# A change to a kernel

A Trainium2 kernel in raw Bass. Each change is traced through the code before it is run; then its result is given, and at the end why.

## The inputs

From the reference program:

~~~python
D_MODEL = 2048
BATCH = 1
SEQ = 256
DEPTH = 1
GMLP_WIDTH = 1024
GMLP_GROUPS = 8
GMLP_GROUP_DIM = GMLP_WIDTH // GMLP_GROUPS
CHUNK = 128
ATTN_HEADS = 8
HEAD_DIM = 128
ATTN_WIDTH = ATTN_HEADS * HEAD_DIM
Q_LORA_RANK = 512
IDX_HEADS = 16
IDX_HEAD_DIM = 64
IDX_ROPE_DIM = 32
INDEX_TOPK = 256
QUERY_BLOCK = 128
ROPE_THETA = 10000.0
FFN_HIDDEN = -(-8 * D_MODEL // (3 * 256)) * 256
N_MOD = 6
NORM_EPS = 1e-6
COL_UV = 0
COL_QLAT = COL_UV + 2 * GMLP_WIDTH
COL_K = COL_QLAT + Q_LORA_RANK
COL_V = COL_K + ATTN_WIDTH
COL_KIDX = COL_V + ATTN_WIDTH
COL_IDXW = COL_KIDX + IDX_HEAD_DIM
COL_GATE = COL_IDXW + IDX_HEADS
IN_COLS = COL_GATE + 2 * D_MODEL
DEPTH_2 = 2
N_A_LAYERS = DEPTH_2 // 2
N_B_LAYERS = DEPTH_2 - N_A_LAYERS
RMS_EPS = 1e-6
E_A = D_MODEL
POOL_WINDOWS = (2, 4, 8, 16)
N_POOL_GROUPS = len(POOL_WINDOWS)
POOL_GROUP_DIM = E_A // N_POOL_GROUPS
HEADS_PER_GROUP = D_MODEL // HEAD_DIM
DILATED_PAIRS = ((128, 1), (512, 4), (2048, 16))
NEG_INF = -1e30
def setup_inputs(seed=0):
    out = dict(first_inputs(seed))
    for name, value in second_inputs(seed + 1).items():
        if name != "x":
            out[name + "_2"] = value
    return out
def setup_inputs(seed=0):
    import zlib
    import numpy as np
    out = dict(_drawn_inputs(seed))
    spreads = {}
    factors = {'gmlp_ln_b': 8.0, 'kidx_ln_b': 5.438, 'norm_kv_2': 3.58, 'norm_b_2': 3.432}
    for name, (base, spread) in spreads.items():
        noise = np.random.default_rng([zlib.crc32(name.encode()), seed]).standard_normal(out[name].shape)
        drawn = base * np.exp(spread * noise) if base else spread * noise
        out[name] = __import__('jax').numpy.asarray(drawn.astype(out[name].dtype))
    for name, factor in factors.items():
        out[name] = (out[name] * factor).astype(out[name].dtype)
    return out
~~~

## The kernel

This version passes the check below. Parts that the changes do not touch are left out, as marked.

~~~python
from contextlib import ExitStack, contextmanager
import numpy as np
import concourse.bass as bass
from concourse import mybir
F32 = mybir.dt.float32
F32R = mybir.dt.float32r
BF16 = mybir.dt.bfloat16
ALU = mybir.AluOpType
ACT = mybir.ActivationFunctionType
AX_X = mybir.AxisListType.X
P = 128
TT = 2
T = TT * P
D = 2048
KD = D // P
N = 512
UNIT = 1024
RING = 4
GW = 1024
HEADS1, HEADS2, HD = 8, 16, 128
# ... lines 21 to 26 left out
NG = 3
# ... lines 28 to 44 left out
Q_HEADS = 4
Q_TILES = HEADS2 // Q_HEADS * NG
# ... lines 47 to 53 left out
HALF_TILES = KD // 2
# ... lines 55 to 81 left out
START_SLOTS, LATE_SLOTS = 6, 4
# ... lines 83 to 85 left out
LATE_SUMS = [LATE[b * KD + KD - 1] + 3 * half for b in range(LATE_WIDE) for half in range(2)]
# ... lines 87 to 94 left out
TILES_BEFORE_OUT_A = TILES_BEFORE_DOWN + 4 + 8
TILES_BEFORE_OUT_B = TILES_BEFORE_OUT_A + 4 + 8 + Q_TILES + 4
TURNED_BEFORE_FFN = 2 + KD // 2 + 2 * 4
KX_COPIED = KD // 2 + 1
# ... lines 99 to 111 stand in the diff
    def at(self, name, div=1):
        n = self.n.get(name, 0) // div
        step = self.steps.get(name, 0)
        if self.turn is None or not step:
            return n
        assert step % div == 0
        return self.turn * (step // div) + n
    def up(self, name, k=1, div=1):
        self.n[name] = self.n.get(name, 0) + k
        return self.at(name, div)
# ... lines 122 to 125 left out
    def loop(self, engine, turns, **steps):
        first = dict(self.n)
        self.steps = steps
        with engine.Fori(0, turns) as turn:
            self.turn = turn
            yield turn
        self.turn, self.steps = None, {}
        done = {k: v - first.get(k, 0) for k, v in self.n.items() if v != first.get(k, 0)}
        assert done == steps, (done, steps)
        for k, s in steps.items():
            self.n[k] = first.get(k, 0) + turns * s
def two_blocks(nc, x_in, fm_in, row_in, table_in, mask1_in, mask2_in, pool_in, ws_in, kidx_in,
               wa, wb, wc, out):
    with ExitStack() as ctx:
        def sem(name):
            return ctx.enter_context(nc.semaphore(name))
        top = [nc.sbuf_base + 127 & ~127]
        def sb(name, shape, dt=F32, at=None):
            size = int(np.prod(shape[1:])) * (2 if dt == BF16 else 4)
            if at is None:
                at = top[0] + 31 & ~31
                top[0] = at + size
            return nc.alloc_sbuf_tensor_at(name, shape, dt, offset=at)
        raw = sb("raw", [P, RING, UNIT])
# ... lines 150 to 154 left out
        tok = sb("tok", [P, 2, TT, N])
# ... lines 156 to 162 left out
        ropeC = sb("ropeC", [P, TT, HD])
        ropeS = sb("ropeS", [P, TT, HD])
# ... lines 165 to 180 left out
        h_at = top[0]
        Hh = sb("Hh", [P, KD, T], F32R)
        Hl = sb("Hl", [P, KD, T], F32R)
        free = top[0]
        KB = 1024
# ... lines 186 to 231 left out
        late_raw = [sb(f"late_raw{i}", [P, UNIT], at=at) for i, at in enumerate(
            (q_at, q_at + 4 * KB, x_at, x_at + 8 * KB))]
        hidh = sb("hidh", [P, FK, T], F32R, at=free)
        hidl = sb("hidl", [P, FK, T], F32R, at=free + FK * T * 4)
        macc_end = sb("macc_end", [P, UNIT], at=free + 2 * FK * T * 4)
        fmix = sb("fmix", [P, TT, D], at=h_at)
        gm2 = sb("gm2", [P, D], at=h_at + 16 * KB)
        zh = sb("zh", [P, KD, T], F32R, at=free)
        zl = sb("zl", [P, KD, T], F32R, at=free + 16 * KB)
        hbh = sb("hbh", [P, KD, T], F32R, at=free + 32 * KB)
        hbl = sb("hbl", [P, KD, T], F32R, at=free + 48 * KB)
        top[0] = free + 64 * KB
        u = sb("u", [P, TT, N])
        ph = sb("ph", [P, 4, T], F32R)
        pl = sb("pl", [P, 4, T], F32R)
# ... lines 247 to 253 stand in the diff
        top[0] = free + 64 * KB
# ... lines 255 to 261 stand in the diff
            end1, top[0], free + 2 * FK * T * 4 + UNIT * 4, nc.sbuf_usable_end)
        acc = ctx.enter_context(nc.psum_tensor("acc", [P, 4, N], F32))
        tb = ctx.enter_context(nc.psum_tensor("tb", [P, 4, N], F32))
# ... lines 265 to 285 left out
        acc_free = [sem(f"acc_free{i}") for i in range(4)]
        tb_free = [sem(f"tb_free{i}") for i in range(4)]
        tok_ready = sem("tok_ready")
# ... lines 289 to 294 stand in the diff
        hid_split = sem("hid_split")
        u_turned = sem("u_turned")
        u_taken = sem("u_taken")
# ... lines 298 to 321 left out
        s_ready = sem("s_ready")
# ... lines 323 to 325 left out
        o_ready = sem("o_ready")
# ... lines 327 to 361 left out
        blocks_out = sgt[:].rearrange("p a (j m) -> p (a j) m", j=2)
# ... lines 363 to 367 left out
        def _(sp):
            sp.dma_start(fm[:], fm_in).then_inc(fm_loaded, 16)
            c = Counts()
            def load(src):
# ... lines 372 to 377 left out
                sp.dma_start(raw[:, s, 0:src.shape[-1]], src).then_inc(raw_loaded[s], 16)
# ... lines 379 to 426 left out
        def _(pool):
# ... lines 428 to 454 left out
            for n in range(FT):
                pool.wait_ge(hid_blocks, n + 1)
                for i in range(4):
# ... lines 458 to 463 stand in the diff
            def split(units, n_wide=UNIT):
                for _ in range(units):
                    n = 4 * 80 if c.n.get("unit", 0) in NARROW else n_wide
                    c.up("raw", MODS.get(c.n.get("unit", 0), 0))
                    r, s = c.slot("raw", RING), c.slot("unit", RING)
                    act.wait_ge(raw_loaded[r], c.at("raw", RING) * 16 + 16)
                    c.up("raw")
                    act.wait_ge(unit_used, c.at("unit") + 1)
                    act.activation(hi[:, s, 0:n], raw[:, r, 0:n], ACT.Copy).then_inc(hi_ready, 1)
                    c.up("unit")
            def split_to(unit, n=UNIT):
                split(unit - c.n.get("unit", 0), n)
# ... lines 476 to 493 left out
            def copy_tile(dst, k):
                for b in range(2):
                    act.wait_ge(tr_copy, c.up("copy"))
                    act.activation(dst[:, cols(k + 2 * b, 2), :], tb[:, b, :].rearrange("p (k t) -> p k t", k=2),
                                   ACT.Copy).then_inc(tb_free[b], 1)
            def read_out(dst_of, pair, func=ACT.Copy, scaled=False):
                for tt in range(TT):
                    ins = act.activation(dst_of(tt), acc[:, 2 * pair + tt, :], func,
                                         scale=rstd[:, tt:tt + 1] if scaled else 1.0)
                    ins.then_inc(acc_free[2 * pair + tt], 1)
# ... lines 504 to 517 left out
            def store_gate(i):
                act.wait_ge(row_ready, c.up("row"))
                act.activation(gate_row[:], tb[0:KD, 2, 0:P], ACT.Copy).then_inc(row_copied, 1)
                act.wait_ge(row_copied, i + 1)
                act.sem_inc(tb_free[2], 1)
# ... lines 523 to 535 left out
            def put_by(part):
                finished(4 if part == 0 else 2 + 2 * part + 1)
                for tt in range(TT):
                    b = 2 * (part % 2) + tt
                    act.activation(part_at(part, tt), acc[:, b, :], ACT.Copy).then_inc(acc_free[b], 1)
# ... lines 541 to 543 left out
            def scale_first():
# ... lines 545 to 548 left out
                act.activation(Hh[:, 0:2, :], xnT[:, 0:2, :], ACT.Copy).then_inc(in_hi, 1)
# ... lines 550 to 554 left out
            def scale_in(q):
# ... lines 556 to 560 left out
                act.activation(Hh[:, 4 * q:4 * q + 4, :], xnT[:, 4 * q:4 * q + 4, :], ACT.Copy).then_inc(in_hi, 1)
# ... lines 562 to 570 left out
            for n in (slice(0, D // 2), slice(D // 2, D)):
                for tt in range(TT):
                    act.activation(xn[:, tt, n], x[:, tt, n], ACT.Copy, scale=rstd[:, tt:tt + 1]).then_inc(start_normed, 1)
            for k in range(KD // 2):
                act.wait_ge(tr_copy, c.up("copy"))
                act.activation(xnT[:, 2 * k:2 * k + 2, :], tb[:, k % 3, :].rearrange("p (k t) -> p k t", k=2), ACT.Copy)\
                    .then_inc(tb_free[k % 3], 1)
            for b in range(3):
                act.wait_ge(tb_free[b], 1 + len(range(b, KD // 2, 3)))
# ... lines 580 to 613 left out
            act.activation(kxT[0:80, :], tb[0:80, 2, 0:T], ACT.Copy).then_inc(tb_free[2], 1)
            split_to(K3B)
            act.wait_ge(tr_copy, c.up("copy"))
            act.activation(kx[:], tb[:, 2, 0:TT * 80].rearrange("p (t n) -> p t n", t=TT), ACT.Copy).then_inc(tb_free[2], 1)
# ... lines 618 to 633 left out
            act.wait_ge(tr_copy, c.up("copy"))
            act.activation(kT2[0:64, 0, :], tb[0:64, 2, 0:T], ACT.Copy)
            act.activation(kT2[64:128, 1, :], tb[64:128, 2, 0:T], ACT.Copy).then_inc(tb_free[2], 1)
# ... lines 637 to 658 left out
            for upto in range(GATES0 + 10, MERGE0 + 6):
# ... lines 660 to 669 left out
                if since_turn == 0 and 0 <= turn_of < HEADS1:
                    act.wait_ge(tr_copy, c.up("copy"))
                    act.activation(pt1[:], tb[:, 1, 0:384], ACT.Copy).then_inc(tb_free[1], 1)
# ... lines 673 to 709 left out
            act.wait_ge(half_done, c.up("half"))
# ... lines 711 to 749 left out
            def hidden_hi(n, turned):
                act.wait_ge(hid_turned, turned)
                for tt in range(TT):
                    act.activation(hidh[:, cols(n * 4, 4), tt * P:(tt + 1) * P].rearrange("p k (i t) -> p k i t", i=4),
                                   turned_half(tt), ACT.Copy).then_inc(hid_hi, 1)
# ... lines 755 to 780 left out
            for tt in range(TT):
                if tt == 0:
                    act.wait_ge(half_done, c.up("half"))
# ... lines 784 to 800 left out
            for kt in range(2):
                act.wait_ge(tr_split, c.up("split"))
                act.activation(Hh[:, kt, :], tb[:, kt, 0:T], ACT.Copy, scale=vec("norm_a", kt)).then_inc(first_normed, 1)
# ... lines 804 to 836 left out
            with c.loop(act, 2, unit=16, raw=16, split=4, acc0=1, acc1=1) as i:
                for e in range(2):
                    split(7)
                    n = c.up(f"acc{e}")
                    for tt in range(TT):
                        act.wait_ge(acc_free[2 * e + tt], n + 1)
                        act.activation(x[:, tt, cols((i * 2 + e) * N, N)], tok[:, e, tt, :], ACT.Copy)
                        ins = act.activation(junk[:, tt, :], tok[:, e, tt, :], ACT.Square, accum_out=ssqp[:, tt, cols(i * 2 + e, 1)])
# ... lines 845 to 849 left out
                        take_hi(hbh, k, b, lambda j: vec("norm_b", k + j))
                        if b == 0:
                            split(1)
# ... lines 853 to 873 stand in the diff
                    act.wait_ge(att_ready, c.up("att"))
                    ins = act.activation(att2[:, at], att2[:, at], ACT.Exp, bias=nmax[:, tt:tt + 1],
                                         accum_out=esum[:, tt:tt + 1])
                ins.then_inc(exp_ready, 1)
            def take_keys(head):
                split_to(SCORES_AT[head] + 3 + 4)
                act.wait_ge(tr_copy, c.up("copy"))
                act.activation(pt2[:], tb[:, 3, 0:384], ACT.Copy).then_inc(tb_free[3], 1)
            def gate(i):
# ... lines 883 to 922 stand in the diff
            gate(3)
            take_hi_tile(Hh, 12)
            act.wait_ge(s_ready, HEADS1 + HEADS2)
            act.wait_ge(s_ready, HEADS1 + HEADS2)
            for i in range(2):
                act.dma_start(nf[:, i * GW:(i + 1) * GW], row_in[2 + i].partition_broadcast(P)).then_inc(row_loaded, 16)
            c.n["acc0"] = c.n["acc1"] = TILES_BEFORE_OUT_B // 2
# ... lines 930 to 953 left out
        def _(dve):
            c = Counts()
            def chain(ins):
                ins.then_inc(dve_chain, 1)
                dve.wait_ge(dve_chain, c.up("chain"))
            def split(units, n_wide=UNIT):
                for _ in range(units):
                    n = 4 * 80 if c.n.get("unit", 0) in NARROW else n_wide
                    if c.n.get("unit", 0) in TAKES:
                        add_up_block()
                    for q, kt in START_AT.get(c.n.get("unit", 0), ()):
                        start_unit(q, kt)
                    if c.n.get("unit", 0) in LATE:
                        late_unit(LATE.index(c.n["unit"]))
                    r, s = c.slot("raw", RING), c.slot("unit", RING)
                    dve.wait_ge(hi_ready, c.up("unit"))
                    dve.tensor_tensor(lo[:, s, 0:n], raw[:, r, 0:n], hi[:, s, 0:n].bitcast(F32), ALU.subtract)\
                        .then_inc(unit_split, 1)
                    c.up("raw")
            def split_to(unit, n=UNIT):
                split(unit - c.n.get("unit", 0), n)
            def tile_done(ahead=RING):
                dve.wait_ge(unit_used, c.at("unit") + (RING - ahead))
            def late_unit(i):
# ... lines 978 to 992 left out
                else:
                    s = c.slot("raw", RING)
                    dve.wait_ge(raw_loaded[s], c.at("raw", RING) * 16 + 16)
# ... lines 996 to 1013 left out
            def gated_gain(gate, gain):
                dve.tensor_tensor(fG[:], modfm[:, gate:gate + KD], vec(gain, 0, KD), ALU.mult).then_inc(gate_ready, 1)
# ... lines 1016 to 1026 left out
            def base_of(tt):
                chain(dve.tensor_reduce(ssq[:, tt], ssqp[:, tt, 0:3], AX_X, ALU.add))
# ... lines 1029 to 1031 left out
            def sum_squares(parts=4):
                chain(dve.tensor_reduce(ssq[:], ssqp[:, :, 0:parts], AX_X, ALU.add))
            def layer_norm_stats(src, chunks):
                for tt in range(TT):
                    for i, chunk in enumerate(chunks):
                        ins = dve.bn_stats(stats[:, tt, i, :], src(tt, chunk))
                chain(ins)
                for tt in range(TT):
                    ins = dve.bn_aggr(mv[:, tt, :], stats[:, tt, 0:len(chunks), :])
                chain(ins)
# ... lines 1042 to 1048 stand in the diff
                for tt in range(TT):
                    at, tmp, o = h4(src(tt) if src else acc[:, 2 * pair + tt, 0:width]), h4(sgt[:, tt, 0:width]), h4(dst(tt))
                    ins = dve.tensor_tensor(tmp[:, :, 0:half], at[:, :, half:rot], spread(sin[:, tt, 0:half]), ALU.mult)
                    if tt == 1:
                        chain(ins)
                    dve.tensor_tensor(tmp[:, :, half:rot], at[:, :, 0:half], spread(sin[:, tt, half:rot]), ALU.mult)
                    ins = dve.tensor_tensor(o[:, :, 0:rot], at[:, :, 0:rot], spread(cos[:, tt, 0:rot]), ALU.mult)
                    if rot < dim:
                        ins = dve.tensor_copy(o[:, :, rot:dim], at[:, :, rot:dim])
                    if src is None:
                        ins.then_inc(acc_free[2 * pair + tt], 1)
                for tt in range(TT):
                    tmp, o = h4(sgt[:, tt, 0:width]), h4(dst(tt))
# ... lines 1062 to 1068 stand in the diff
                                            src_hi[:, cols(k, 2), :].bitcast(F32), ALU.subtract)
                else:
                    for j in range(2):
                        ins = dve.scalar_tensor_tensor(dst[:, cols(k + j, 1), :], tb[:, b:b + 1, j * T:(j + 1) * T], gain(j),
                                                       src_hi[:, cols(k + j, 1), :].bitcast(F32), ALU.mult, ALU.subtract)
                if last:
                    ins.then_inc(tb_free[b], 1)
            def take_lo_tile(dst, src_hi, k, gain=None, banks=(0, 1)):
                for i, b in enumerate(banks):
                    dve.wait_ge(tr_hi, c.up("hi"))
                    take_lo(dst, src_hi, k + 2 * i, b, gain and (lambda j, i=i: gain(2 * i + j)))
            def masked_scores(att, parts, tokens):
                for dst, scores, mask, free in parts:
                    ins = dve.scalar_tensor_tensor(dst, scores, SCALE, mask, ALU.mult, ALU.add)
                    if free is not None:
                        ins.then_inc(free, 1)
# ... lines 1085 to 1105 left out
            def start_rows(m):
                half, s = m // HALF_TILES, m % START_SLOTS
# ... lines 1108 to 1129 left out
            def start_base(i):
                pair = pair_of(i)
                dve.wait_ge(mod_summed, i + 1)
                dve.tensor_tensor(pair(modfm[:, 0:8]), pair(tb[:, 3, BASE_COLS:BASE_COLS + 8]), pair(vec("b_mod", 0, 8)), ALU.add)                    .then_inc(mod_based, 1)
            def start_pair_input(i):
                k = 2 * i
                pair = pair_of(i)
# ... lines 1137 to 1165 left out
            for b in range(3):
                dve.wait_ge(tb_free[b], 1 + len(range(b, KD // 2, 3)))
# ... lines 1168 to 1176 left out
            dve.tensor_tensor(Hl[:, 0:2, :], xnT[:, 0:2, :], Hh[:, 0:2, :].bitcast(F32), ALU.subtract).then_inc(in_split, 1)
# ... lines 1178 to 1180 left out
            def add_part(q, part, pair, last):
                dve.wait_ge(unit_used, RING + last + 1)
                for tt in range(TT):
                    dve.wait_ge(acc_free[2 * (part % 2) + tt], part // 2 + 2)
                    dve.tensor_tensor(part_at(part, tt), acc[:, 2 * pair + tt, :], part_at(part, tt), ALU.add)                        .then_inc(acc_free[2 * pair + tt], 1)
# ... lines 1186 to 1203 left out
            for tt in range(TT):
                dve.tensor_scalar(tok[:, 0, tt, :], tb[:, tt, :], rstd[:, tt:tt + 1], None, ALU.mult)\
                    .then_inc(tb_free[tt], 1)
# ... lines 1207 to 1216 left out
            dve.wait_ge(tb_free[2], 1 + len(range(2, KD // 2, 3)) + 2)
# ... lines 1218 to 1226 left out
            def turn_query(t):
                split_to(QI3 + 4 * t + 5)
                tile_done(3)
                dve.wait_ge(tr_copy, TOK_TURNED[t])
                dve.wait_ge(tok_ready, t + 2)
# ... lines 1232 to 1236 left out
            def add_uv(part):
# ... lines 1238 to 1240 left out
                dve.sem_inc(uv_summed, 1)
# ... lines 1242 to 1245 left out
            keys = (slice(T, T + P), slice(0, T))
# ... lines 1247 to 1277 left out
            def gate_u(first):
                for g in range(first, first + 4):
# ... lines 1280 to 1285 left out
                    if g % 2 == 1:
                        ins.then_inc(tb_free[b], 1)
# ... lines 1288 to 1310 left out
            def attended(head):
                dve.wait_ge(o_ready, c.up("o"))
                for tt in range(TT):
                    ins = dve.tensor_scalar(O1[:, tt, cols(head * HD, HD)], tb[:, 2, tt * P:(tt + 1) * P],
                                            resum[:, tt:tt + 1], None, ALU.mult)
                ins.then_inc(tb_free[2], 1)
            for head in range(HEADS1 + 1):
                if head < HEADS1:
                    split_to(HEAD_AT[head] + 5)
                    dve.wait_ge(tr_copy, COPIES_BEFORE_K2 - HEADS1 + head)
                    dve.wait_ge(s_ready, c.up("s"))
# ... lines 1322 to 1340 left out
            def merge_b(j):
# ... lines 1342 to 1349 left out
                ins.then_inc(tok_ready, 1)
# ... lines 1351 to 1361 left out
            def gated_tile(dst, gains, pair, col):
                dve.wait_ge(gate_loaded, 16 if gains is gm1 else 32)
                for tt in range(TT):
                    dve.wait_ge(evac, c.up("evac"))
                    dve.tensor_tensor(dst[:, tt, cols(col, N)], acc[:, 2 * pair + tt, :], gains[:, cols(col, N)], ALU.mult)\
                        .then_inc(acc_free[2 * pair + tt], 1)
# ... lines 1368 to 1417 left out
            split_x(0).then_inc(tb_free[0], 1)
            dve.sem_inc(tb_free[1], 1)
            split(1)
            for k in range(1, KD // 2):
# ... lines 1422 to 1425 left out
                split_x(k).then_inc(tb_free[(k + 1) % 4], 1)
# ... lines 1427 to 1435 left out
            def hidden(units=6):
                split(units)
                tile_done(2)
                for tt in range(TT):
                    dve.tensor_tensor(tok[:, 0, tt, :], acc[:, 2 + tt, :], sgt[:, tt, :], ALU.mult).then_inc(acc_free[2 + tt], 1)
# ... lines 1441 to 1450 stand in the diff
                hidden_lo(n - 1, TT * (n - 1))
                hidden()
            add_bias(GATE_F, KD)
            gated_gain(GATE_F, "g_post_ffn")
            with c.loop(dve, FT - FFN_MOD, unit=16, raw=16, hidden=1) as n:
# ... lines 1456 to 1484 left out
            for kt in range(2):
                dve.wait_ge(first_normed, kt + 1)
                dve.scalar_tensor_tensor(Hl[:, kt, :], tb[:, kt, 0:T], vec("norm_a", kt), Hh[:, kt, :].bitcast(F32),
                                         ALU.mult, ALU.subtract).then_inc(tb_free[kt], 1)
# ... lines 1489 to 1501 left out
            def pooled_group(g, first=8):
# ... lines 1503 to 1508 left out
                for b in range(2):
                    dve.sem_inc(tb_free[2 + b], 1)
# ... lines 1511 to 1530 left out
                for tt in range(TT):
                    dve.tensor_tensor(tok[:, 1, tt, :], tb[:, 2 + tt, :], sgt[:, tt, :], ALU.mult).then_inc(tb_free[2 + tt], 1)
# ... lines 1533 to 1537 left out
            with c.loop(dve, 2, unit=16, raw=16, hi=4) as i:
                for e in range(2):
# ... lines 1540 to 1545 left out
                    for b in range(2):
                        k = t * 4 + 2 * b
                        dve.wait_ge(tr_hi, c.up("hi"))
                        take_lo(Hl, Hh, k, b, lambda j: vec("norm_kv", k + j), last=False)
# ... lines 1550 to 1553 left out
            dve.wait_ge(evac, c.up("evac", 4))
            sum_squares()
            rms(D)
            for table in (ropeC, ropeS):
# ... lines 1558 to 1578 stand in the diff
                by_group = lambda ap: ap.rearrange("p (g t) -> p g t", t=P)
                masked_scores(att2, (
                    (att2[:, 0:2 * T], tb[:, 0, :], mask2[:, 0:2, :].rearrange("p g t -> p (g t)"), tb_free[0]),
                    (att2[:, 2 * T:S1], tb[:, 1, 0:T], mask2[:, 2, :], tb_free[1]),
                    (att2[:, S1:S1 + P], tb[:, 2, 0:P], mask2[:, 0, P:T], None),
                    (by_group(att2[:, S1 + P:]), by_group(tb[:, 2, P:NG * P]), mask2[:, 1:, P:T], tb_free[2])),
                    ((1, slice(0, S1)), (0, slice(S1, S1 + NG * P))))
                dve.wait_ge(exp_ready, c.up("exp"))
                dve.reciprocal(resum[:], esum[:])
                for g in range(1, NG):
                    for at, w in ((0, T), (S1, P)):
                        ins = dve.tensor_tensor(att2[:, at:at + w], att2[:, at:at + w], att2[:, at + g * w:at + (g + 1) * w],
                                                ALU.add)
                        if g == 1 and at:
                            chain(ins)
                ins.then_inc(p_ready, 1)
            def attended(head):
                split_to(SCORES_AT[head] + 4 + 4)
                dve.wait_ge(o_ready, c.up("o"))
                for tt in range(TT):
                    ins = dve.tensor_scalar(O2[:, tt, cols(head * HD, HD)], tb[:, 2, tt * P:(tt + 1) * P], resum[:, tt:tt + 1],
                                            None, ALU.mult)
                ins.then_inc(tb_free[2], 1)
            def gated(i):
                split_to(GATE_B + 8 * i + 12)
                for tt in range(TT):
                    dve.wait_ge(acc_free[2 * (i % 2) + tt], (TILES_BEFORE_OUT_B - 4 + i) // 2 + 2)
                    ins = dve.tensor_tensor(tok[:, 0, tt, :], O2[:, tt, i * N:(i + 1) * N], sgt[:, tt, :], ALU.mult)
                ins.then_inc(tok_ready, 1)
# ... lines 1608 to 1644 stand in the diff
            take_lo_tile(Hl, Hh, 12)
            for i in range(3):
                split(8)
                tile_done()
# ... lines 1649 to 1660 left out
            for tt in range(TT):
                if tt == 0:
                    dve.wait_ge(half_done, c.up("half"))
# ... lines 1664 to 1672 left out
        def _(pe):
            c = Counts()
            pe.sem_inc(unit_used, RING)
            pe.sem_inc(mod_read, 2)
            pe.sem_inc(hi_ready, FIRST_UNITS)
            pe.sem_inc(unit_split, FIRST_UNITS)
            for b in range(4):
                pe.sem_inc(acc_free[b], 1)
                pe.sem_inc(tb_free[b], 1)
# ... lines 1682 to 1692 left out
            def open_tile(pair, n=N):
                for tt in range(TT):
                    pe.wait_ge(acc_free[2 * pair + tt], c.at(f"acc{pair}") + 1)
                c.up(f"acc{pair}")
                return lambda tt: acc[:, 2 * pair + tt, 0:n]
            def unit(dst, h, l, k, kts, n, first, last, between=None):
# ... lines 1699 to 1701 left out
                pe.wait_ge(unit_split, c.at("raw"))
# ... lines 1703 to 1705 left out
            def tile(h, l, pair, units, n=N, kts=2, k=0, dst=None, before={}, after={}, between=None):
                if dst is None:
                    dst = open_tile(pair, n)
                for i in range(units):
                    if i in before:
                        before[i]()
                    unit(dst, h, l, k + kts * i, kts, n, i == 0, i == units - 1, between if i == 0 else None)
                    if i in after:
                        after[i]()
# ... lines 1715 to 1739 left out
            def read_out(pair):
                for tt in range(TT):
                    pe.wait_ge(acc_free[2 * pair + tt], c.at(f"acc{pair}") + 1)
            def taken(*banks):
                for b in banks:
                    pe.wait_ge(tb_free[b], c.at(f"tb{b}") + 1)
# ... lines 1746 to 1748 left out
            def transpose_pair(src, b, done):
# ... lines 1750 to 1753 left out
                ins.then_inc(done, 1)
# ... lines 1755 to 1757 left out
            def transpose_tok(slot, done):
                transpose_tile(lambda tt: tok[:, slot, tt, :], done)
            def turned(slot, done=tr_copy):
                pe.wait_ge(tok_ready, c.up("tok"))
                transpose_tok(slot, done)
# ... lines 1763 to 1788 left out
            def sum_rows(m):
                half, s = m // HALF_TILES, m % START_SLOTS
# ... lines 1791 to 1797 left out
            def sum_half(half):
                pe.wait_ge(mod_used, start_used((half + 1) * HALF_TILES))
# ... lines 1800 to 1819 left out
            def index_unit(q):
# ... lines 1821 to 1823 left out
                pe.wait_ge(unit_split, c.at("raw"))
# ... lines 1825 to 1877 left out
            def index_weights():
# ... lines 1879 to 1881 left out
                ins.then_inc(tr_copy, 1)
# ... lines 1883 to 1885 left out
            def index_keys():
# ... lines 1887 to 1890 left out
                ins.then_inc(tr_copy, 1)
# ... lines 1892 to 1936 left out
            def scores(head):
                fill(0)
                pe.matmul(tb[:, 0, 0:T], qT[:, head, P:T], kT[:, head, :], start=True, stop=True)
                pe.matmul(tb[:, 0, T:T + P], qT[:, head, 0:P], kT[:, head, 0:P], start=True, stop=True)\
                    .then_inc(s_ready, 1)
            def key_major(head):
# ... lines 1943 to 1946 left out
                ins.then_inc(tr_copy, 1)
            def output(head):
# ... lines 1949 to 1953 left out
                pe.matmul(tb[:, 2, HD:2 * HD], pt1[:, P:T], vh(1), start=False, stop=True).then_inc(o_ready, 1)
# ... lines 1955 to 1971 left out
            def turn_y(k):
                if k < 4:
                    src = lambda tt, j: z[:, tt, GW + (2 * k + j) * P:GW + (2 * k + j + 1) * P]
                else:
                    if k % 2 == 0:
                        taken(2)
                    src = lambda tt, j: O1[:, tt, (2 * k - 8 + j) * P:(2 * k - 7 + j) * P]
# ... lines 1979 to 2020 left out
            tile(Hh, Hl, 0, 8, before={k: (lambda k=k: pe.wait_ge(*split_by[k])) for k in range(KD // 2)},
                 after={k: (lambda k=k: turn_x(k + 3)) for k in range(KD // 2 - 3)})
# ... lines 2023 to 2027 left out
            for t in range(4):
                if t == 0:
                    tile(hidh, hidl, 0, FK // 2, before={i: (lambda n=n: pe.wait_ge(hid_split, n)) for i, n in ((0, FT - 1), (FK // 2 - 2, FT))},
                         after={1: lambda: gate_rows_out(1)})
# ... lines 2032 to 2069 left out
            pooling_group(0, before={k: (lambda k=k: pe.wait_ge(*split_by[k])) for k in range(KD // 2)},
                          after={k: (lambda k=k: turn_x3(k + 3)) for k in range(KD // 2 - 3)},
                          between=lambda: pe.wait_ge(*second_x3))
            with c.loop(pe, 3, unit=20, raw=20, acc0=1, acc1=1, tb0=1, tb1=1, tb2=2, tb3=2) as g:
                pooling_group(g + 1, after={1: last_group})
            with c.loop(pe, 2, unit=16, raw=16, acc0=1, acc1=1, tb0=2, tb1=2):
                for e in range(2):
# ... lines 2077 to 2079 left out
                        transpose_tok(1 - e, tr_split)
                    tile(zh, zl, e, 8, before={6: split_now}, after={1: last_tile})
            def last_out():
# ... lines 2083 to 2105 stand in the diff
                fill(3)
                S1 = NG * T
                for i, at in enumerate((0, P, S1)):
                    ins = pe.transpose(tb[:, 3, i * P:(i + 1) * P], att2[:, at:at + P], ident[:])
                ins.then_inc(tr_copy, 1)
            def output(head):
                taken(3)
                fill(2)
                vh = lambda tt: v2[:, tt, head * HD:(head + 1) * HD]
                pe.matmul(tb[:, 2, 0:HD], pt2[:, T:T + P], vh(0), start=True, stop=True)
                pe.matmul(tb[:, 2, HD:2 * HD], pt2[:, 0:P], vh(0), start=True, stop=False)
                pe.matmul(tb[:, 2, HD:2 * HD], pt2[:, P:T], vh(1), start=False, stop=True).then_inc(o_ready, 1)
            def attention_after(unit):
                for head in range(HEADS2):
                    if unit == SCORES_AT[head] + 3:
# ... lines 2121 to 2129 stand in the diff
                if unit in GATE_TURNED_AT:
                    turned(0, tr_split)
            for t in range(Q_TILES + 4):
                tile(hbh, hbl, t % 2, 8, after={i: (lambda u=QB + 8 * t + i: attention_after(u)) for i in range(8)})
            for t in range(4):
                if t == 0:
                    tile(Hh, Hl, 0, 8, before={6: split_now}, after={1: lambda: turned(0, tr_split)})
                elif t < 3:
                    tile(Hh, Hl, t % 2, 8)
                else:
                    tile_by_halves(Hh, Hl, 1, 8)
# ... lines 2141 to 2145 left out
def _rope(dim):
    inv = 1.0 / (np.float32(10000.0) ** (np.arange(0, dim, 2, dtype=np.float32) / np.float32(dim)))
    ang = np.arange(T, dtype=np.float32)[:, None] * inv[None, :].astype(np.float32)
    cos, sin = np.cos(ang), np.sin(ang)
# ... lines 2150 to 2159 left out
def _layout(a):
# ... lines 2161 to 2181 left out
    keys, values, us, vs = (at_k, at_k + N), (at_v, at_v + N), (0, N), (GW, GW + N)
# ... lines 2183 to 2208 left out
    stream, at, first = [wmod[0:RING_MODS], wa[0:min(MODS)]], RING_MODS, min(MODS)
    for unit in sorted(MODS):
        stream += [wa[first:unit], wmod[at:at + 1]]
        at, first = at + 1, unit
# ... lines 2213 to 2233 left out
~~~

## The check

Each version is built for the chip and then run in the instruction-level simulator with its race detector on. The run must end, and the outputs must be finite and agree with the reference within bounds. A version can fail by a data race, a semaphore race, a deadlock, NaN or inf, wrong values, a read of memory that it has not written, or a refusal by the build. The simulator fills memory that was never written with NaN and refuses most reads of bytes that still belong to an earlier tile.

## Change 1, to the kernel above

~~~diff
--- before.py
+++ after.py
@@ -99,13 +99,10 @@
 TOK_TURNED = KX_COPIED + 2, KX_COPIED + 4, KX_COPIED + 7, KX_COPIED + 9
 COPIES_BEFORE_K2 = TOK_TURNED[3] + 4 + HEADS1
 QB = A_UNITS
-QUERIES_AT = {n: QB + 24 * (n // 3) + (13, 19, 27)[n % 3] for n in range(Q_TILES)}
-SCORES_AT = {h: QB + 24 * (h // Q_HEADS + 1) + 5 + 6 * (h % Q_HEADS) for h in range(HEADS2)}
+SCORES_AT = {h: QB + 24 * (h // Q_HEADS + 1) + 9 + 6 * (h % Q_HEADS) for h in range(HEADS2)}
 GATE_B = QB + B_UNITS
-GATE_TURNED_AT = [GATE_B + 13, GATE_B + 19, GATE_B + 27]
-def copies_with(n):
-    b, g = divmod(n, NG)
-    return COPIES_BEFORE_K2 + 8 + 2 * (n + 1) + (0 if b == 0 else 4 * (b - 1) + 1 + g + (g == 2))
+GATE_TURNED_AT = [GATE_B + 12, GATE_B + 18, GATE_B + 30]
+MOVED = 16 * 16
 class Counts:
     def __init__(self):
         self.n, self.turn, self.steps = {}, None, {}
@@ -247,7 +244,7 @@
         uT = sb("uT", [P, 4, T])
         inverses = sb("inverses", [P, max(WINDOWS)])
         sums = [u[:].rearrange("p a (b t) -> p (a b) t", b=2), tok[:, 0].rearrange("p a (b t) -> p (a b) t", b=2)]
-        k2T = sb("k2T", [P, HEADS2, T], at=free)
+        k2T = sb("k2T", [P, HEADS2 // Q_HEADS, 4, TT * P], at=free)
         v2 = sb("v2", [P, TT, D], at=free + 16 * KB)
         nf = sb("nf", [P, D], at=free)
         xg = sb("xg", [P, TT, 3 * N], at=free + 16 * KB)
@@ -255,7 +252,8 @@
         O2 = sb("O2", [P, TT, D])
         top[0] = max(top[0], free + 64 * KB + 4 * KB + 8 * KB + 6 * KB)
         mask2 = sb("mask2", [P, NG, T])
-        qT2 = [sb(f"qT2_{i}", [P, Q_HEADS * NG, T], at=h_at + i * 20 * KB) for i in range(2)]
+        qT2 = [[sb(f"qT2_{i}_{g}", [P, 4, TT * P], at=h_at + at * KB) for g, at in enumerate(ats)]
+               for i, ats in enumerate(((0, 4, 16), (8, 24, 28)))]
         att2 = sb("att2", [P, NG * 384])
         pt2 = sb("pt2", [P, 384], at=tok_at + TT * N * 4)
         assert max(end1, top[0], free + 2 * FK * T * 4 + UNIT * 4) <= nc.sbuf_usable_end, (
@@ -289,6 +287,12 @@
         tr_split = sem("tr_split")
         tr_hi = sem("tr_hi")
         tr_copy = sem("tr_copy")
+        keys_rotated = sem("keys_rotated")
+        key_blocks = sem("key_blocks")
+        keys_moved = sem("keys_moved")
+        queries_rotated = sem("queries_rotated")
+        query_blocks = sem("query_blocks")
+        queries_moved = sem("queries_moved")
         hid_blocks = sem("hid_blocks")
         hid_turned = sem("hid_turned")
         hid_hi = sem("hid_hi")
@@ -458,6 +462,21 @@
                     for j in range(4):
                         pool.dma_start(blocks_in[32 * j:32 * j + 32, i, :], blocks_out[32 * i:32 * i + 32, j, :])\
                             .then_inc(hid_turned, 16)
+            for n in range(HEADS2 // Q_HEADS):
+                pool.wait_ge(key_blocks, n + 1)
+                for i in range(4):
+                    for j in range(4):
+                        pool.dma_start(k2T[32 * j:32 * j + 32, n, i, :], blocks_out[32 * i:32 * i + 32, j, :])\
+                            .then_inc(keys_moved, 16)
+            for n in range(Q_TILES):
+                b, g = divmod(n, NG)
+                if b > 1 and g == 0:
+                    pool.wait_ge(s_ready, HEADS1 + Q_HEADS * (b - 1))
+                pool.wait_ge(query_blocks, n + 1)
+                for i in range(4):
+                    for j in range(4):
+                        pool.dma_start(qT2[b % 2][g][32 * j:32 * j + 32, i, :], blocks_out[32 * i:32 * i + 32, j, :])\
+                            .then_inc(queries_moved, 16)
         @block.scalar
         def _(act):
             c = Counts()
@@ -853,21 +872,11 @@
             split(1)
             root()
             act.wait_ge(rstd_ready, c.at("var"))
-            with c.loop(act, 4, unit=16, raw=16, copy=2) as i:
-                split(6)
-                copy_tile(k2T, i * 4)
-                split(8)
+            with c.loop(act, 4, unit=16, raw=16) as i:
+                split(14)
                 tile_done()
                 read_out(lambda tt: v2[:, tt, cols(i * N, N)], 1, scaled=True)
                 split(2)
-            def take_queries(n):
-                b, g = divmod(n, NG)
-                split_to(QUERIES_AT[n] + 5)
-                for bank in range(2):
-                    act.wait_ge(tr_copy, c.up("copy"))
-                    k = 2 * bank * NG + g
-                    act.activation(qT2[b % 2][:, k:k + NG + 1:NG, :], tb[:, bank, :].rearrange("p (k t) -> p k t", k=2), ACT.Copy)\
-                        .then_inc(tb_free[bank], 1)
             def exponents(head):
                 split_to(SCORES_AT[head] + 5)
                 for tt, at in ((1, slice(0, NG * T)), (0, slice(NG * T, NG * (T + P)))):
@@ -883,40 +892,30 @@
                 split_to(GATE_B + 8 * i + 12)
                 tile_done()
                 read_out(lambda tt: sgt[:, tt, :], i % 2, ACT.Silu, scaled=True)
-            for b in range(HEADS2 // Q_HEADS + 1):
+            for b in range(1, HEADS2 // Q_HEADS + 1):
                 head = Q_HEADS * (b - 1)
                 if b > 1:
+                    take_keys(head - 2)
+                    exponents(head - 1)
                     take_keys(head - 1)
-                if b > 0:
-                    take_queries(3 * b - 1)
-                    exponents(head)
                 if b == 4:
+                    act.wait_ge(queries_moved, MOVED * Q_TILES)
                     gate(0)
-                if b > 0:
-                    take_keys(head)
-                    exponents(head + 1)
-                if b < 4:
-                    take_queries(3 * b)
-                else:
+                exponents(head)
+                take_keys(head)
+                if b == 4:
                     split_to(GATE_TURNED_AT[0] + 4)
                     take_hi_tile(Hh, 0)
-                if b > 0:
-                    take_keys(head + 1)
+                    gate(1)
+                exponents(head + 1)
+                take_keys(head + 1)
                 if b == 4:
-                    gate(1)
-                if b > 0:
-                    exponents(head + 2)
-                if b < 4:
-                    take_queries(3 * b + 1)
-                else:
                     split_to(GATE_TURNED_AT[1] + 4)
                     take_hi_tile(Hh, 4)
-                if b > 0:
-                    take_keys(head + 2)
-                if b == 4:
-                    gate(2)
-                if b > 0:
-                    exponents(head + 3)
+                exponents(head + 2)
+            take_keys(HEADS2 - 2)
+            gate(2)
+            exponents(HEADS2 - 1)
             take_keys(HEADS2 - 1)
             split_to(GATE_TURNED_AT[2] + 4)
             take_hi_tile(Hh, 8)
@@ -1042,7 +1041,7 @@
                 dve.tensor_scalar(var[:], mv[:, :, 1:2].rearrange("p t a -> p (t a)"), EPS, None, ALU.add)\
                     .then_inc(var_ready, 1)
                 inverse_root()
-            def rotate(pair, dst, heads, dim, half, cos, sin, width=N, src=None):
+            def rotate(pair, dst, heads, dim, half, cos, sin, width=N, src=None, done=tok_ready):
                 h4 = lambda ap: ap.rearrange("p (h d) -> p h d", h=heads)
                 spread = lambda ap: ap.unsqueeze(1).to_broadcast([P, heads, ap.shape[-1]])
                 rot = 2 * half
@@ -1062,7 +1061,15 @@
                     ins = dve.tensor_tensor(o[:, :, 0:rot], o[:, :, 0:rot], tmp[:, :, 0:rot], ALU.add)
                     if tt == 0:
                         chain(ins)
-                ins.then_inc(tok_ready, 1)
+                ins.then_inc(done, 1)
+            def turn_blocks(out_of, done):
+                for tt in range(TT):
+                    ins = dve.transpose(out_of(tt), tok[:, 0, tt, :].rearrange("p (k j c) -> p j k c", k=4, j=4))
+                ins.then_inc(done, 1)
+            def head_major(tt):
+                return blocks_out[:, :, tt * P:(tt + 1) * P].rearrange("p j (k t) -> p j k t", k=4)
+            def head_minor(tt):
+                return blocks_out.rearrange("p j (t s k) -> p j s k t", s=TT, k=4)[:, :, tt]
             def take_lo(dst, src_hi, k, b, gain=None, last=True):
                 if gain is None:
                     ins = dve.tensor_tensor(dst[:, cols(k, 2), :], tb[:, b, :].rearrange("p (k t) -> p k t", k=2),
@@ -1441,10 +1448,7 @@
                 n = c.up("hidden")
                 for tt in range(TT):
                     dve.wait_ge(acc_free[2 + tt], n + (TILES_BEFORE_OUT // 2 + 3))
-                for tt in range(TT):
-                    ins = dve.transpose(blocks_out[:, :, tt * P:(tt + 1) * P].rearrange("p j (k t) -> p j k t", k=4),
-                                        tok[:, 0, tt, :].rearrange("p (k j c) -> p j k c", k=4, j=4))
-                ins.then_inc(hid_blocks, 1)
+                turn_blocks(head_major, hid_blocks)
                 split(10)
             hidden(FFN0 + 18 - c.n["unit"])
             for n in range(1, FFN_MOD):
@@ -1558,21 +1562,26 @@
                 for tt in range(TT):
                     ins = dve.tensor_scalar(table[:, tt, :], table[:, tt, :], rstd[:, tt:tt + 1], None, ALU.mult)
             chain(ins)
-            c.n["copy"] = COPIES_BEFORE_K2
-            with c.loop(dve, 4, unit=16, raw=16, copy=2, chain=2):
+            with c.loop(dve, 4, unit=16, raw=16, chain=2) as n:
                 split(5)
                 tile_done(3)
-                dve.wait_ge(tr_copy, c.at("copy"))
-                c.up("copy", 2)
-                rotate(0, lambda tt: tok[:, 0, tt, :], 4, HD, HD // 2, ropeC, ropeS)
-                split(11)
+                rotate(0, lambda tt: tok[:, 0, tt, :], 4, HD, HD // 2, ropeC, ropeS, done=keys_rotated)
+                split(1)
+                dve.wait_ge(keys_rotated, n + 1)
+                turn_blocks(head_minor, key_blocks)
+                split(10)
+                dve.wait_ge(keys_moved, n * MOVED + MOVED)
             dve.wait_ge(mask_loaded, 16)
             S1 = NG * T
             def turn_queries(n):
                 split_to(QB + 8 * n + 11)
                 dve.wait_ge(unit_used, RING + QB + 8 * n + 8)
-                dve.wait_ge(tr_copy, copies_with(n - 1) if n else COPIES_BEFORE_K2 + 8)
-                rotate(n % 2, lambda tt: tok[:, 0, tt, :], 4, HD, HD // 2, ropeC, ropeS)
+                if n > 0:
+                    dve.wait_ge(queries_moved, MOVED * n)
+                rotate(n % 2, lambda tt: tok[:, 0, tt, :], 4, HD, HD // 2, ropeC, ropeS, done=queries_rotated)
+                split(1)
+                dve.wait_ge(queries_rotated, n + 1)
+                turn_blocks(head_minor, query_blocks)
             def softmax(head):
                 split_to(SCORES_AT[head] + 5)
                 dve.wait_ge(s_ready, c.up("s"))
@@ -1608,37 +1617,36 @@
             def gated_lo(i):
                 split_to(GATE_TURNED_AT[i] + 5)
                 take_lo_tile(Hl, Hh, 4 * i)
-            for b in range(HEADS2 // Q_HEADS + 1):
+            turn_queries(0)
+            turn_queries(1)
+            for b in range(1, HEADS2 // Q_HEADS + 1):
                 head = Q_HEADS * (b - 1)
-                if b > 0:
-                    turn_queries(3 * b - 1)
+                turn_queries(3 * b - 1)
                 if b > 1:
+                    attended(head - 2)
+                    softmax(head - 1)
                     attended(head - 1)
-                if b > 0:
-                    softmax(head)
                 if b < 4:
                     turn_queries(3 * b)
                 else:
+                    dve.wait_ge(query_blocks, Q_TILES)
                     gated(0)
-                if b > 0:
-                    attended(head)
+                softmax(head)
+                attended(head)
+                if b < 4:
                     softmax(head + 1)
-                if b == 4:
+                    turn_queries(3 * b + 1)
+                    attended(head + 1)
+                else:
                     gated_lo(0)
-                if b > 0:
+                    gated(1)
+                    softmax(head + 1)
                     attended(head + 1)
-                if b < 4:
-                    turn_queries(3 * b + 1)
-                else:
-                    gated(1)
-                if b > 0:
-                    softmax(head + 2)
-                if b == 4:
                     gated_lo(1)
-                if b > 0:
-                    attended(head + 2)
-                    softmax(head + 3)
+                softmax(head + 2)
             gated(2)
+            attended(HEADS2 - 2)
+            softmax(HEADS2 - 1)
             attended(HEADS2 - 1)
             gated_lo(2)
             gated(3)
@@ -2083,23 +2091,26 @@
                 read_out(1)
                 transpose_tok(1, tr_split)
             tile(Hh, Hl, 0, 8, before={6: split_now}, after={1: last_out})
-            tile(Hh, Hl, 1, 8, after={1: lambda: turned(0)})
-            with c.loop(pe, 3, unit=16, raw=16, acc0=1, acc1=1, tb0=1, tb1=1, tok=1):
+            tile(Hh, Hl, 1, 8)
+            with c.loop(pe, 3, unit=16, raw=16, acc0=1, acc1=1):
                 tile(Hh, Hl, 0, 8)
-                tile(Hh, Hl, 1, 8, after={1: lambda: turned(0)})
-            def turned_queries(n):
-                pe.wait_ge(tok_ready, c.up("tok"))
-                transpose_tok(0, tr_copy)
+                tile(Hh, Hl, 1, 8)
             def scores(head):
-                q = lambda g, at, n: qT2[head // Q_HEADS % 2][:, head % Q_HEADS * NG + g, at:at + n]
-                k = lambda n: k2T[:, head, 0:n]
+                b, at = head // Q_HEADS, head % Q_HEADS
+                if head == 0:
+                    pe.wait_ge(keys_moved, MOVED * (HEADS2 // Q_HEADS))
+                if head % Q_HEADS == 0:
+                    pe.wait_ge(queries_moved, MOVED * NG * (b + 1))
+                by_token = lambda ap: ap.rearrange("p i (t s k) -> p s k (i t)", s=TT, k=Q_HEADS)[:, :, at]
+                queries, keys = [by_token(qT2[b % 2][g]) for g in range(NG)], by_token(k2T[:, b])
                 fill(0)
                 fill(1)
                 for g in range(NG):
-                    pe.matmul(tb[:, g // 2, (g % 2) * T:(g % 2 + 1) * T], q(g, P, P), k(T), start=True, stop=True)
+                    pe.matmul(tb[:, g // 2, (g % 2) * T:(g % 2 + 1) * T].rearrange("p (s t) -> p s t", s=TT), queries[g][:, 1], keys,
+                              start=True, stop=True)
                 fill(2)
                 for g in range(NG):
-                    ins = pe.matmul(tb[:, 2, g * P:(g + 1) * P], q(g, 0, P), k(P), start=True, stop=True)
+                    ins = pe.matmul(tb[:, 2, g * P:(g + 1) * P], queries[g][:, 0], keys[:, 0], start=True, stop=True)
                 ins.then_inc(s_ready, 1)
             def key_major(head):
                 pe.wait_ge(p_ready, c.up("p"))
@@ -2121,9 +2132,6 @@
                         key_major(head)
                     if unit == SCORES_AT[head] + 4:
                         output(head)
-                for n in range(Q_TILES):
-                    if unit == QUERIES_AT[n]:
-                        turned_queries(n)
                 for head in range(HEADS2):
                     if unit == SCORES_AT[head]:
                         scores(head)
~~~

### Trace

1. Hunks in order.
 - Constants: `QUERIES_AT` and `copies_with` go, `SCORES_AT` starts at +9, `GATE_TURNED_AT` is +12, +18, +30, `MOVED` = 256.
 - `k2T` becomes [P,4,4,256]. `qT2` becomes six 4 KiB tiles at h_at + (0,4,16) and (8,24,28) KiB.
 - Six semaphores are added.
 - Pool gains 16 DMAs per key tile and per query tile.
 - ACT loses the key and query copies, and its attention order changes.
 - `rotate` gains `done`. `turn_blocks`, `head_major` and `head_minor` are new.
 - The FFN turn uses `turn_blocks(head_major, ...)`, the same access patterns as before.
 - The DVE key loop, `turn_queries` and DVE order change.
 - PE drops `turned(0)` for keys and queries. `scores` reads strided operands.

2. Space. `k2T` is 4·4·256·4 = 16 KiB at `free`, ending where `v2` begins. The query tiles lie inside the 32 KiB of Hh and Hl, pairwise disjoint. No growth.

3. Layout. `turn_blocks` puts in[32i+t, head k, 32j+c] at sgt partition 32i+c, block j, column 8t+4s+k (s = tt). The DMA `k2T[32*j:32*j+32, n, i, :]` from `blocks_out[32*i:32*i+32, j, :]` puts it on partition 32j+c, which is the head dimension. `by_token` groups (i t): steps 256 and 8, with 32·8 = 256, so one step of 8 over 128 tokens. Moving `keys` is [P,2,128], token 128s+32i+t; the PSUM output is viewed as (s t), 256 fp32 within one bank. `queries[g][:, 1]` is tokens 128..255. Old slot k·NG+g also meant head k of tile g, so the mapping agrees. Partitions come from dim 0 everywhere.

4. Does the second use of `sgt` race? `rotate` uses it as tmp, `dve.wait_ge(keys_rotated, n + 1)` precedes the transpose, and that semaphore is on the last add. The next rotate overwrites `sgt` only after `keys_moved` ≥ 256(n+1): 256, 512, 768, 1024. Query 0 follows the 1024 wait; query n waits 256n: 256 for n=1, 2816 for n=11. The Trainium skill's DMA page says only a full count proves that data landed. Each wait is for the entire issued total, since the next 16 DMAs need a later `key_blocks` or `query_blocks`. No mixed increments.

5. Do the removed `tr_copy` waits leave `tok` unprotected? PE no longer reads keys or queries from `tok`. Before the first key rotate, DVE has passed its `tr_hi` waits and `evac`, covering the earlier transposes and ACT reads. `pt2` is in slot 1, while rotate and gate use slot 0. Closed. `tok_ready` loses 16 increments and PE loses 16 `c.up("tok")`; `tr_copy` and ACT's copy count lose the same 32. The tb0 and tb1 fills and frees fall together. The key loop totals are 5+1+10 = 16 units and chain 2; ACT's are 14+2.

6. First writes over Hh/Hl. `query_blocks` 1 follows `unit_used` ≥ RING+QB+8, after all key and value tiles. Keys over zh follow the K tile. Tile 6 reuses buffer 0 after `s_ready` ≥ 12 (heads 0–3); tile 9 reuses buffer 1 after 16 (heads 4–7). PE waits 768, 1536, 2304, 3072 before heads 0, 4, 8, 12, and 1024 for keys.

7. Gate writes. Hh 0–3 (0–4 KiB), Hl 0–3 (16–20) and Hh 4–7 (4–8) overlap buffer 0, last read by head 11. ACT reaches `take_hi_tile(Hh, 0)` after `take_keys(12)`. Hh 8–11 and Hl 8–11 overlap buffer 1, and are written after `take_keys(15)`. Hh 12–15 touches no query tile; Hl 28–32 KiB comes later still. Silu into `sgt` waits `queries_moved` ≥ 3072. `gate(1)` follows `take_hi_tile(Hh, 0)`, which implies `gated(0)` finished reading. `gated(1)` overwrites tok after `gated_lo(0)` waited `tr_hi`, so PE had read it. gate(2) and gate(3) have the same order.

8. Does the early schedule deadlock? Take units relative to QB. Scores(0) come after 33, key_major after 36, output after 37. DVE: turn 2 to 28, turn 3 to 36, softmax(0) to 38, attended(0) to 41, softmax(1) to 44, turn 4 splits unit 44. Unit U needs U−3 units used: unit 44 needs 41, while PE can go on to 42 before waiting for p_ready(1), already given. ACT splits 44 in `take_keys(1)` (to 46, needing 42 used), available after unit 41. Attended(1) to 47 needs 43 used, which PE reaches before output(1) after 43. Closed.

9. Middle, block 2. Attended(3) to 59, turn 6 waits for 56 used and splits 59, and output(3) is after 55. Scores(4) after 57 need tiles 3–5, moved already because turn 6 waited for 6·256. Pool's tile 6 needs head 3's scores (after 51). Softmax(5) to 68, then turn 7 splits 68, whose hi comes in `take_keys(5)` to 70. No cycle.

10. Last block, with gate tiles from 96. Turn 11 splits to 100; ACT's `take_keys(10)` also reaches 100. ACT reaches 106 and waits 3072, which DVE and Pool supply. Gate(0) needs 104 used, and scores(12) come later, after 105. After 108, key_major(12) then the turn; banks 0 and 1 were freed by softmax(12). Attended(12) splits unit 112, whose hi ACT gives in gate(1) after `take_hi_tile(Hh, 0)`; that needs only the 108 turn. Scores(13) after 111 wait for banks freed by `gated_lo(0)`, which follows attended(12). The turn after 114 likewise closes with `gated_lo(1)`.

11. The tail puts `gated(2)` before attended(14). It splits to 124 and ACT does so in `take_keys(14)`, after key_major(14) at 120; gate(2) then frees acc. Scores(15) after 123 need bank 2, freed by attended(14), which waits for output(14) after 121. The 126 turn has tok_ready from gated(2) and banks from softmax(15). Attended(15)'s unit 130 gets hi in gate(3), after `take_hi_tile(Hh, 8)`. No cycle.

12. Is `att2` overwritten early? Every softmax(h+1) still follows attended(h), whose `o_ready` implies key_major(h) read it. O2 columns for gated(2) are heads 8–11, done. Closed.

13. Operands: DVE transposes fp32 SBUF to SBUF as the FFN does, the output now at step 8; DMAs touch SBUF only. The helpers `fill` and `transpose_tile` are partly out of view. The riskiest access is the DVE and Pool reuse of `sgt`, closed by `dve.wait_ge(queries_moved, MOVED * n)` and ACT's `MOVED * Q_TILES` wait. No fault emerges; the forecast is a pass.

Verdict before the run: it passes the check (chance of passing: 84 in 100).

### Result

The version failed with a data race.

~~~text
RaceCondition: Single-core race (core 0)
READ(O2_145) without proper synchronization with prior op WRITE(O2_145) which is DVE instruction #1974, but this READ is only synchronized with DVE instructions through #1970.
Prior Instruction I-9004 : DVE TensorScalarPtr wait:S[o_ready]>=24 out=[dt.float32@O2_145_set+1920:[[4096, 128], [1, 128]]] in=[dt.float32@tb_set+1024:[[2048, 128], [1, 128]], dt.float32@resum_76_set:[[2, 128], [1, 1]]] op0=AluOpType.mult reverse0=False op1=AluOpType.bypass reverse1=False apply_transpose=False is_tensor_scalar_addr=False is_scalar_tensor_tensor=False is_tensor_tensor_scan=False negate_second_output=False 
Current Instruction I-9013 : DVE TensorTensor wait:S[acc_free2]>=60 out=[dt.float32@tok_53_set:[[2048, 128], [1, 512]]] in=[dt.float32@O2_145_set+1536:[[4096, 128], [1, 512]], dt.float32@sgt_78_set:[[1024, 128], [1, 512]]] op=AluOpType.mult 
~~~

## Trying a fix

Both message lines are DVE's. The write waits `o_ready` 24 = 8+16 and lands at O2+1920 = 15·128: `attended(15)`, tt 0. The read at O2+1536 is `gated(3)`. DVE work is known complete only through #1970, before #1974. Formerly `SCORES_AT[15]` was QB+119: `attended` split to 127, then `gated_lo(2)` to 128, so unit 127, needed by gate tile 3 (units 120–127), carried completion through PE and ACT's `acc_free`. Starting `SCORES_AT` at +9 makes it QB+123: `attended` first splits to 131, `gated_lo(2)` adds none, and `gated(3)` adds only unit 131, which that tile never consumes. DVE must wait for both O2 writes. Chaining the second covers both; `tb_free[2]` then rises after that wait. Gates 0–2 read older heads, followed by consumed splits.

~~~diff
--- before.py
+++ after.py
@@ -1608,5 +1608,6 @@
                     ins = dve.tensor_scalar(O2[:, tt, cols(head * HD, HD)], tb[:, 2, tt * P:(tt + 1) * P], resum[:, tt:tt + 1],
                                             None, ALU.mult)
-                ins.then_inc(tb_free[2], 1)
+                chain(ins)
+                dve.sem_inc(tb_free[2], 1)
             def gated(i):
                 split_to(GATE_B + 8 * i + 12)
~~~

The chain wait orders both O2 writes before every later DVE read. PE still gets one `tb_free[2]` increment per head from `attended`, after the reads of bank 2 have completed. No chained call lies inside a counted loop, so `chain=2` holds, and no space changes. The wait is on DVE's own finished work, so no cycle is added. What remains is a later fault that this stop hid, in the tail or in the values. Chance of passing: 86 in 100.

The patched version passed the check.

The run confirms that the wait on `chain(ins)` cures the fault for the check; the patched version was not run on a chip. It adds more order than needed: all 16 heads wait, though only head 15 lacked a path, so a wait for that head alone would be another place to mend. That gate tile 3 takes units QB+120 to QB+127 rests in part on left-out lines: those of `B_UNITS` and of `tile_by_halves`. "No chained call lies inside a counted loop" holds for `attended`; `rotate` chains in the key loop.

## Why change 1 failed

The rule that decides the case comes from the message: a DVE read of what DVE wrote needs a semaphore path or an explicit drain, program order not being enough. Before the change, one unit split after the last O2 write supplied that path, because PE's wait on `unit_split` for it stood in the way of the gate tile that DVE awaited.

The Trainium skill's VectorE page measures stale same-engine reads, but says that one intervening DVE op removes them. Here the tt = 1 op, the `take_lo` subtractions and a split intervene.

On a chip. Only the checker objects to this; by the code and the pages no harm to the result on a chip follows (not run).

The trace in hindsight. Step 13's "No fault emerges; the forecast is a pass." was false. Step 12 holds for `att2`, which it asked about, and its sentence "O2 columns for gated(2) are heads 8–11, done." is true. But it looked only at a gate tile whose heads were finished earlier and never asked what orders `gated(3)` behind `attended(15)`. Steps 9 to 11 followed the units for deadlock only. Step 11 even noted unit 130 for `attended(15)`, without seeing that this puts unit 127's split before the O2 write.

DVE program order was taken as enough. The printed `split_to(SCORES_AT[head] + 4 + 4)` and `split_to(GATE_TURNED_AT[i] + 5)`, set against the last unit of gate tile 3, would have shown the gap.

To carry over. When a constant moves where a result is written among the splits of a stream, recount which split issued after the write the consumer's awaited tile still needs; that split may be the only semaphore path ordering a same-engine read-after-write.
